# A change to a kernel

A Trainium2 kernel in Tile. Each change is traced through the code before it is run; then its result is given, and at the end why.

## The inputs

From the reference program:

~~~python
D_MODEL = 2048
BATCH = 1
SEQ = 512
DEPTH = 1
CHUNK = 64
N_META = 16
QB = 128
N_BUCKETS = 32
MAX_DISTANCE = 128
A_HEADS = 8
A_HEAD_DIM = 128
KV_RANK = 256
IDX_HEADS = 16
IDX_DIM = 64
TOPK_MAX = 256
B_HEADS = 8
B_QK_DIM = 64
B_V_DIM = 128
A_WIDTH = A_HEADS * A_HEAD_DIM
B_WIDTH = B_HEADS * B_V_DIM
IN_SIZES = (A_WIDTH, KV_RANK, A_WIDTH, IDX_HEADS * IDX_DIM, IDX_DIM, IDX_HEADS,
            2 * B_HEADS * B_QK_DIM, 2 * B_HEADS * B_QK_DIM, B_WIDTH, B_WIDTH,
            D_MODEL, D_MODEL)
IN_WIDTH = (3 * A_WIDTH + KV_RANK + IDX_HEADS * IDX_DIM + IDX_DIM + IDX_HEADS
            - A_WIDTH + 4 * B_HEADS * B_QK_DIM + 2 * B_WIDTH + 2 * D_MODEL)
EPS = 1e-6
kernel_name = "chunk_causal_dsa_diffattn_gated_hybrid"
_drawn_inputs = setup_inputs
def setup_inputs(seed: int = 0) -> dict:
    key = jax.random.key(seed)
    ks = jax.random.split(key, 18)
    f32 = jnp.float32
    nrm = lambda k, shape, s: jax.random.normal(k, shape, f32) * s
    L = DEPTH
    return {
        "x": nrm(ks[0], (BATCH, SEQ, D_MODEL), 1.0),
        "meta_tokens": nrm(ks[1], (N_META, D_MODEL), 1.0),
        "rel_bias": nrm(ks[2], (N_BUCKETS, A_HEADS + B_HEADS), 0.5),
        "pre_norm_w": 1.0 + nrm(ks[3], (L, D_MODEL), 0.02),
        "w_in": nrm(ks[4], (L, D_MODEL, IN_WIDTH), D_MODEL ** -0.5),
        "kv_norm_w": 1.0 + nrm(ks[5], (L, KV_RANK), 0.02),
        "w_uk": nrm(ks[6], (L, KV_RANK, A_HEADS, A_HEAD_DIM), KV_RANK ** -0.5),
        "w_uv": nrm(ks[7], (L, KV_RANK, A_HEADS, A_HEAD_DIM), KV_RANK ** -0.5),
        "idx_k_norm_w": 1.0 + nrm(ks[8], (L, IDX_DIM), 0.02),
        "idx_k_norm_b": nrm(ks[9], (L, IDX_DIM), 0.02),
        "diff_lambda": nrm(ks[10], (L, 4, B_QK_DIM), 0.1),
        "diff_subln_w": 1.0 + nrm(ks[11], (L, B_V_DIM), 0.02),
        "w_o_a": nrm(ks[12], (L, A_WIDTH, D_MODEL), A_WIDTH ** -0.5),
        "w_o_b": nrm(ks[13], (L, B_WIDTH, D_MODEL), B_WIDTH ** -0.5),
        "w_out": nrm(ks[14], (L, D_MODEL, D_MODEL), D_MODEL ** -0.5),
        "post_norm_w": 1.0 + nrm(ks[15], (L, D_MODEL), 0.02),
    }
def setup_inputs(seed=0):
    import zlib
    import numpy as np
    out = dict(_drawn_inputs(seed))
    spreads = {}
    factors = {'kv_norm_w': 8.0,
     'idx_k_norm_w': 4.185,
     'idx_k_norm_b': 4.735,
     'diff_subln_w': 3.893,
     'post_norm_w': 3.881}
    for name, (base, spread) in spreads.items():
        noise = np.random.default_rng([zlib.crc32(name.encode()), seed]).standard_normal(out[name].shape)
        drawn = base * np.exp(spread * noise) if base else spread * noise
        out[name] = __import__('jax').numpy.asarray(drawn.astype(out[name].dtype))
    for name, factor in factors.items():
        out[name] = (out[name] * factor).astype(out[name].dtype)
    return out
~~~

## The kernel

This version passes the check below. Parts that the changes do not touch are left out, as marked.

~~~python
from contextlib import ExitStack
import numpy as np
import concourse.bass as bass
# ... lines 4 to 9 stand in the diff
F16 = mybir.dt.float16
BF16 = mybir.dt.bfloat16
I32 = mybir.dt.int32
AF = mybir.ActivationFunctionType
ALU = mybir.AluOpType
AX = mybir.AxisListType
PSUM = bass.MemoryType.PSUM
P = 128
D = 2048
KT = D // P
NM = 16
SEQ = 512
T = NM + SEQ
TH = T // 2
NH = 8
NIH = 16
NB = SEQ // P
NKB = [NM + P * (b + 1) for b in range(NB)]
# ... lines 28 to 34 left out
NF = 656
# ... lines 36 to 41 left out
TILES = ([("ckv", j, OFF_CKV + P * j) for j in range(2)] + [("ik", 0, OFF_IK)]
         + [("iq", j, OFF_IQ + P * j) for j in range(8)]
         + [(n, h, o + P * h) for h in range(NH)
            for n, o in (("qb", OFF_QB), ("kb", OFF_KB), ("vb", OFF_VB))]
         + [("qa", h, OFF_QA + P * h) for h in range(NH)]
         + [("za", h, OFF_ZA + P * h) for h in range(NH)]
# ... lines 48 to 55 stand in the diff
TIDX = {(n, j): i - NFIRST for i, (n, j, _) in enumerate(TILES)}
def f32(ap):
    return ap.bitcast(F32)
@with_exitstack
def layer_kernel(ctx, tc, xt_d, xn_d, cols_d, w0_d, wi_d, wkv_d, wo_d, wout_d, lam_d, post_d,
                 oh_d, rb_d, out_d):
    nc = tc.nc
    fscr = nc.dram_tensor("bias_by_distance", [NIH, NF], F32, kind="Internal")
    frep = nc.dram_tensor("bias_rows", [NIH, P, NF], F32, kind="Internal")
    HB = [P, 512]
    uscr = [nc.dram_tensor(f"u{k}_f32", HB, F32, kind="Internal").ap() for k in range(KT)]
    oscr = [nc.dram_tensor(f"o{i}_f32", HB, F32, kind="Internal").ap() for i in range(2 * NH)]
    gscr = [nc.dram_tensor(f"og{i}_f32", HB, F32, kind="Internal").ap() for i in range(2 * NH)]
    sscr = [[nc.dram_tensor(f"sg{a}_{c}", HB, F32, kind="Internal").ap() for c in range(KT)] for a in range(2)]
    tscr = [nc.dram_tensor(f"wout_t{i + 1}", [8, P, 1024], F32, kind="Internal").ap() for i in range(4)]
    msq = nc.dram_tensor("o_sumsq", [NH, 512], F32, kind="Internal").ap()
    rsq = nc.dram_tensor("o_rstd", [NH, 512], F32, kind="Internal").ap()
    const = ctx.enter_context(tc.tile_pool(name="const", bufs=1))
    wpool = ctx.enter_context(tc.tile_pool(name="wpool", bufs=2))
    opool = ctx.enter_context(tc.tile_pool(name="opool", bufs=1))
    upool = ctx.enter_context(tc.tile_pool(name="upool", bufs=1))
    ps = ctx.enter_context(tc.tile_pool(name="ps", bufs=4, space=PSUM))
    ident = const.tile([P, P], F32, name="ident")
    make_identity(nc, ident)
    ones = const.tile([P, P], F32, name="ones")
    nc.vector.memset(ones, 1.0)
    eps = const.tile([P, 1], F32, name="eps")
    nc.vector.memset(eps, EPS)
    cols = const.tile([P, 21], F32, name="cols")
# ... lines 85 to 94 stand in the diff
    uH, uL = [None] * KT, [None] * KT
    def psum():
        return ps.tile([P, 512], F32, tag="a", name="acc")
    def squares(src, dst):
        junk = wpool.tile([P, 1024], BF16, tag="junk", name="junk", bufs=1)
        n = 1
        for x in src.shape[1:]:
            n *= x
# ... lines 103 to 122 stand in the diff
        if slots is not None:
            return split_parts(raw, slots)
        hi = wpool.tile(shape, F32R, tag="hi", name="hi", bufs=2)
        nc.scalar.copy(hi, raw)
        lo = wpool.tile(shape, F32R, tag="lo", name="lo", bufs=2)
        nc.vector.tensor_sub(lo, raw, f32(hi))
        return hi, lo
    def split_parts(raw, slots):
        parts = [pool.tile([P, 512], F32R, tag=tag, name="wt") for pool, tag in slots]
        for i in range(2):
            nc.scalar.copy(parts[i], raw[:, i, :])
            nc.vector.tensor_sub(parts[2 + i], raw[:, i, :], f32(parts[i]))
        return parts[:2], parts[2:]
# ... lines 136 to 154 stand in the diff
            k = slice(8 * hf, 8 * hf + 8)
            split16(self.hi[:, k], self.lo[:, k], self.raw[hf], self.s)
    units = {"todo": [], "now": [], "use": None}
    def advance(hf):
        q = units["now"]
        if hf == 0:
# ... lines 161 to 190 stand in the diff
            e = q[state["pos"]]
            spare = state["spare"][e[2] % 2] if e[0] == "out" and e[2] % 4 >= 2 else None
            state["ready"].append((e[:3],) + convert(e[3], e[4], spare))
            state["pos"] += 1
    def weights(n, j, hf):
        prefetch(4 if n == "out" else 2)
        key, hi, lo = state["ready"].pop(0)
        assert key == (n, j, hf), (key, (n, j, hf))
        return hi, lo
    wt = {"next": 0, "loaded": []}
    def wt_load(pool, tags):
        k, n = divmod(wt["next"], 2)
        wt["next"] += 1
        t = []
        for tag, (ci, di) in zip(tags, ((0, 0), (0, 1), (1, 0), (1, 1))):
            t.append(pool.tile(HB, F32, tag=tag, name="wt"))
            d = nc.sync.dma_start(t[-1], wout_d[ci, di, k, :, 512 * n:512 * n + 512])
            tc.keep_in_program_order(d)
        wt["loaded"].append((k, n, t))
# ... lines 210 to 218 left out
    def proj_iq(j):
        acc = psum()
        for hf in range(2):
            hi, lo = weights("iq", j, hf)
            for k in range(8):
                kk = 8 * hf + k
# ... lines 225 to 227 left out
    def proj_q(n, j):
        acc = psum()
        for hf in range(2):
            w = advance(hf)
            assert w.key == (n, j)
            for kk in range(8 * hf, 8 * hf + 8):
                mm3(acc, w.hi[:, kk], w.lo[:, kk], uH[kk][:, NM:T], uL[kk][:, NM:T],
                    kk == 0, kk == KT - 1)
            yield acc, w.un
    def proj_kv(n, j):
        acc = [psum(), psum()]
        for hf in range(2):
# ... lines 240 to 248 left out
        nc.scalar.activation(dst, ssq, AF.Sqrt, bias=eps, scale=1.0 / n)
# ... lines 250 to 253 left out
    keep = attn.enter_context(tc.tile_pool(name="keep", bufs=1))
    SC = [keep.tile([P, NKB[b]], F32, name=f"sc{b}") for b in range(NB)]
# ... lines 256 to 270 left out
    prep = ExitStack()
    pp = prep.enter_context(tc.tile_pool(name="prep", bufs=1))
    xT = [opool.tile([P, T], F32, tag=f"o{k}", name=f"x{k}") for k in range(KT)]
    def first_weights(kp, c0, c1):
        raw = wpool.tile([P, 2, 3 * P], F32, tag="raw", name="raw3", bufs=4)[:, :, :c1 - c0]
# ... lines 276 to 333 left out
    for r in range(2):
        c = wide_f32(12 + r, "ckv")
        nc.vector.tensor_mul(split2(c), halves(pc[r]), split2(rstd))
        ckv.append(c)
    nat = pp.tile([P, NB + 1, P], F32, name="nat")
    ikn = nat[:, :, :64]
    st = pp.tile([P, NB + 1], F32, name="st")
    stb = st.unsqueeze(2).to_broadcast([P, NB + 1, 64])
    sqc = pp.tile([P, T], F32, tag="sq", name="sqc", bufs=3)
    sqd = pp.tile([P, T], F32, tag="sq", name="sqd", bufs=3)
    rkv = wide_f32(10, "rkv")
    def side0():
        pa, pb = psum(), psum()
        for b in range(NB):
            nc.tensor.transpose(pa[:, b * P:(b + 1) * P], ikT[:, NM + b * P:NM + (b + 1) * P], ident)
        nc.tensor.transpose(pb[:NM, :P], ikT[:, :NM], ident)
        nc.gpsimd.memset(nat[:, NB, :], 0.0)
        nc.vector.tensor_copy(nat[:, :NB, :].rearrange("p a b -> p (a b)"), pa)
        nc.scalar.copy(nat[:NM, NB, :], pb[:NM, :P])
        nc.vector.tensor_scalar(iwn, nat[:, :NB, 64:80], IW_SCALE, None, op0=ALU.mult)
# ... lines 354 to 360 stand in the diff
        for d in (64, 0):
            nc.vector.tensor_tensor(nat[:, :, d:d + 64], ikn, stb, ALU.mult)
    def side1():
        lg = lgt()
        for b in range(NB):
            nc.tensor.transpose(lg[:, 0, b * P:(b + 1) * P], nat[:, b, :], ident)
        nc.tensor.transpose(lg[:, 1, :P], nat[:, NB, :], ident)
        nc.scalar.activation(ikT[:, NM:T], lg[:, 0, :], AF.Identity, scale=cols[:, 18:19], bias=cols[:, 19:20])
        nc.scalar.activation(ikT[:, :NM], lg[:, 1, :NM], AF.Identity, scale=cols[:, 18:19], bias=cols[:, 19:20])
        nc.scalar.copy(IKH, ikT)
        nc.vector.tensor_sub(IKL, ikT, f32(IKH))
        nc.scalar.activation(sqc, ckv[0], AF.Square)
        nc.scalar.activation(sqd, ckv[1], AF.Square)
        nc.gpsimd.tensor_add(sqc, sqc, sqd)
    def side2():
        pk = lgt()
        for t in range(2):
            nc.tensor.matmul(pk[:, t, :TH], ones, sqc[:, t * TH:(t + 1) * TH], start=True, stop=True)
        nc.scalar.activation(split2(rkv), halves(pk), AF.Sqrt, bias=eps, scale=1.0 / 256)
        nc.vector.reciprocal(rkv, rkv)
        for r in range(2):
            nc.vector.scalar_tensor_tensor(ckv[r], ckv[r], cols[:, 16 + r:17 + r], rkv,
                                           op0=ALU.mult, op1=ALU.mult)
# ... lines 384 to 413 stand in the diff
        u = upool.tile([P, 2, T], F16, tag=f"u{k}", name=f"u{k}")
        uH[k], uL[k] = u[:, 0], u[:, 1]
        split16(uH[k], uL[k], xT[k], gs[:, k:k + 1])
    piq = [psum(), psum()]
    nxt = [first_weights(kp, 3 * P, 5 * P) for kp in range(2)]
    for kp in range(KT // 2):
        hi, lo = nxt.pop(0)
        if kp + 2 < KT // 2:
            nxt.append(first_weights(kp + 2, 3 * P, 5 * P))
# ... lines 423 to 426 left out
        if kp == 1:
            u_scale()
        if kp == 2:
            side0()
        if kp == 5:
# ... lines 432 to 442 stand in the diff
    nc.scalar.activation(ldot, ldot, AF.Exp)
    nlam = pp.tile([P, 1], F32, name="nlam")
    nc.vector.tensor_sub(nlam, ldot[:, 1:2], ldot[:, 0:1])
    nc.vector.tensor_scalar(nlam, nlam, -LAM_INIT, None, op0=ALU.add)
    nc.vector.memset(pscale[:, 0:1], 1.0)
    nc.vector.tensor_copy(pscale[:, 1:2], nlam)
    prep.close()
    def stack64(psrc, scale, qpool, tag, bufs):
        q1 = qpool.tile([P, 512], F32R, tag=tag, name="q1", bufs=bufs)
        q2 = qpool.tile([P, 512], F32R, tag=tag, name="q2", bufs=bufs)
        a, b = (scale, scale) if isinstance(scale, float) else (scale[:64], scale[64:])
        nc.scalar.activation(q1[:64], psrc[:64], AF.Copy, scale=a)
        nc.scalar.activation(q2[64:], psrc[64:], AF.Copy, scale=b)
        nc.vector.scalar_tensor_tensor(q1[64:], psrc[:64], a, f32(q1[:64]),
                                       op0=ALU.mult, op1=ALU.subtract)
        nc.vector.scalar_tensor_tensor(q2[:64], psrc[64:], b, f32(q2[64:]),
                                       op0=ALU.mult, op1=ALU.subtract)
# ... lines 460 to 489 left out
    for j in range(8):
        if j < 2:
            acc = piq[j]
        else:
            for acc in proj_iq(j):
                for _ in range(NORMAL.pop(0)):
                    normalise(KN.pop(0))
                scores(*pend.pop(0))
            if j == 6:
                first_units([(n, h) for h in range(NH) for n in ("qb", "kb", "vb")]
                            + [("qa", h) for h in range(NH)] + [("za", h) for h in range(NDIRECT)])
            for h in BIAS_ORDER[:3] if j < 7 else BIAS_ORDER:
                nc.sync.dma_start(frep.ap()[h], bass.AP(tensor=fscr, offset=h * NF, ap=[[0, P], [1, NF]]))
            del BIAS_ORDER[:3]
        q1, q2 = stack64(acc, 1.0, ip, "qs", 6)
        pend += [(q1, 2 * j), (q2, 2 * j + 1)]
    for p_ in pend:
        scores(*p_)
# ... lines 508 to 513 stand in the diff
    ap_ = attn.enter_context(tc.tile_pool(name="attn", bufs=1))
    def topk_ops():
        for b in range(NB):
            n = NKB[b]
            yield lambda b=b, n=n: nc.vector.memset(SC[b][:64, n - 64:n], DENIED)
            full, rest = divmod(TOPK, 8)
            for r in range(full + (rest > 0)):
                def rnd(b=b, r=r):
                    m8 = ap_.tile([P, 8], F32, tag="mx", name="m8", bufs=MXB)
                    nc.vector.max(m8, SC[b])
# ... lines 524 to 526 left out
                    nc.vector.match_replace(SC[b], m8, SC[b], TAKEN)
                yield rnd
            yield lambda b=b: nc.vector.tensor_scalar(SC[b], SC[b], -3.0e38, NEG, op0=ALU.is_gt, op1=ALU.mult)
# ... lines 530 to 534 left out
        for _ in range(n):
# ... lines 536 to 555 left out
    def softmax(srcs, bias, dst, mx, z):
        at = 0
# ... lines 558 to 567 left out
        nc.scalar.activation(dst, dst, AF.Exp, bias=mx, accum_out=z)
    def p_tiles():
        return [ap_.tile([P, NKB[b]], F32, tag=f"pr{b}", name=f"pr{b}") for b in range(NB)]
    def pv_steps(pr, VH, VL, VM, done):
        def tpose(out, b, s):
            nc.tensor.transpose(out, pr[b][:, s], ident)
        def tr():
            groups = [[(3, 3), (0, 0), (0, 1), (0, 2)], [(0, 3), (1, 1), (1, 2), (1, 3)],
                      [(2, 2), (2, 3)]]
            at = 1
            for g in groups:
# ... lines 579 to 581 left out
                src = pt[:, :len(g) * P]
# ... lines 583 to 602 left out
    def b_attend(h, q, kk, vt):
        q1, q2 = q
        Vn = {}
        pr = p_tiles()
# ... lines 607 to 619 left out
        def blk(b):
# ... lines 621 to 624 left out
            dst = [pr[b], ap_.tile([P, T], F32, tag="p2", name="p2", bufs=4)[:, :n]]
            for m, qm in ((0, q1), (1, q2)):
                qs = qm[:, b * P:(b + 1) * P]
                src = []
                for s in [slice(0, NLB[b])] if b < 3 else [slice(0, TH), slice(TH, T)]:
                    lg = bank1()
                    mm2(lg[:, :s.stop - s.start], qs, kk[m][0][:, s], kk[m][1][:, s])
                    src.append(lg[:, :n if b < 3 else TH])
                softmax(src, gb, dst[m], mx[:, 2 * m:2 * m + 2], z[:, m:m + 1])
            nc.vector.reciprocal(z, z)
            nc.vector.tensor_mul(z, z, pscale)
            nc.vector.tensor_scalar(dst[0], dst[0], z[:, 0:1], None, op0=ALU.mult)
            nc.vector.scalar_tensor_tensor(dst[0], dst[1], z[:, 1:2], dst[0], op0=ALU.mult, op1=ALU.add)
        def done(o):
            ob = opool.tile(HB, F32, tag=f"o{h % 2}", name="ob")
            nc.scalar.copy(ob, o)
            nc.sync.dma_start(oscr[NH + h], ob)
            sq = opool.tile(HB, F32, tag=f"o{2 + h % 2}", name="sqo")
            nc.scalar.activation(sq, ob, AF.Square)
            pm = psum()
            nc.tensor.matmul(pm[:1], ones[:, :1], sq, start=True, stop=True)
            row = opool.tile(HB, F32, tag=f"o{4 + h % 2}", name="row")
            nc.scalar.copy(row[:1], pm[:1])
            nc.sync.dma_start(msq[h:h + 1], row[:1])
        def vsel(key):
            return lambda kt: Vn[key][:, kt, :]
# ... lines 651 to 669 stand in the diff
        for i, n in enumerate(("wuk", "wuv")):
            raw = ap_.tile([P, 2, 256], F32, tag="raw2", name="raw2", bufs=2)
            nc.sync.dma_start(raw, wkv_d[j, :, i])
            hi, lo = [ap_.tile([P, 2, 256], F32R, tag=n + x, name=n + x) for x in "hl"]
            nc.scalar.copy(hi, raw)
            nc.vector.tensor_sub(lo, raw, f32(hi))
            small[n, j] = hi, lo
    def a_keys(j):
        hi, lo = small.pop(("wuk", j))
        ks = []
        for i in range(2):
            kh = ap_.tile([P, T], F32R, tag="kk", name="kah", bufs=6)
            kl = ap_.tile([P, T], F32R, tag="kk", name="kal", bufs=6)
            for t in range(2):
                s = slice(TH * t, TH * t + TH)
                acc = psum()
                for r in range(2):
                    mm3(acc[:, :TH], hi[:, r, i * P:(i + 1) * P], lo[:, r, i * P:(i + 1) * P],
# ... lines 688 to 710 left out
    def a_attend(h, q, kk, v):
        qh, ql = q
        kh, kl = kk
        pr = p_tiles()
        g = bias_tile(h)
        def blk(b):
            mx = ap_.tile([P, 8], F32, tag="mx", name="mx", bufs=MXB)
            n = NKB[b]
            gm = ap_.tile([P, T], F32, tag="p2", name="gm", bufs=4)
# ... lines 720 to 722 left out
            src = []
# ... lines 724 to 740 left out
        for _ in range(n):
            if pending:
                pending.pop(0)()
    for h in range(NH):
        for acc, un in proj_q("qb", h):
            step(2 if len(pending) == 7 else 1)
            run_topk(TK.pop(0))
        q = stack64(acc, un, ap_, "q", 4)
        for i in range(2 if h else 0):
            wt_load(opool, [f"o{6 + 4 * ((h + i) % 2) + x}" for x in range(4)])
        for acc, un in proj_kv("kb", h):
            step()
            run_topk(TK.pop(0))
        kk = kstack(acc, un)
        if h == NH - 1:
# ... lines 756 to 758 left out
        for acc, un in proj_kv("vb", h):
            step()
            run_topk(TK.pop(0))
        vt = ap_.tile([P, T], F32, tag="vt", name="vt", bufs=1)
        for t in range(2):
            nc.scalar.activation(vt[:, t * TH:(t + 1) * TH], acc[t][:, :TH], AF.Copy, scale=un)
# ... lines 765 to 776 stand in the diff
        nc.vector.tensor_sub(tt[1], ub[:, 256:], tt[0])
        nc.gpsimd.tensor_sub(tt[3], ub[:, :256], tt[1])
        for i, t in ((0, t0), (2, t1)):
            hl = opool.tile([P, 2, 512], F16, tag=f"o{2 * k + i // 2}", name="tu")
            nc.scalar.copy(hl[:, 0], t)
# ... lines 782 to 789 stand in the diff
        step(len(pending) - 2)
        for acc, un in proj_q("qa", h):
            step()
        una = wpool.tile([P, 1], F32, tag="una", name="una", bufs=2)
        nc.vector.tensor_scalar(una, un, A_SCALE, None, op0=ALU.mult)
        qh = ap_.tile([P, 512], F32R, tag="q", name="qh", bufs=4)
        ql = ap_.tile([P, 512], F32R, tag="q", name="ql", bufs=4)
        nc.scalar.activation(qh, acc, AF.Copy, scale=una)
        nc.vector.scalar_tensor_tensor(ql, acc, una, f32(qh), op0=ALU.mult, op1=ALU.subtract)
        if h % 2 == 0:
            vs = a_values(h // 2)
# ... lines 801 to 808 stand in the diff
        for acc, un in proj_q("za", h):
            step()
        early.append((acc, un))
    attn.close()
    ps2 = ctx.enter_context(tc.tile_pool(name="ps2", bufs=4, space=PSUM))
    FACT = {1: ("A11", "B11"), 2: ("A12", "B21"), 3: ("S4", "B22"), 4: ("A22", "T4"),
            5: ("S1", "T1"), 6: ("S2", "T2"), 7: ("S3", "T3")}
    cnt = {"bank": 0, "conv": 0}
    def bank():
        pp_, tag = ((ps2, "b"), (ps, "a"))[cnt["bank"] % 2]
        cnt["bank"] += 1
        return pp_.tile([P, 512], F32, tag=tag, name="acc")
    class Pair:
        CHAIN = {1: "x", 6: "x", 7: "x", 4: "x", 5: "z", 3: "z", 2: "y"}
        def __init__(self, pool, load, con):
            self.pool, self.load, self.con = pool, load, con
# ... lines 825 to 835 stand in the diff
        def mm(self, i):
            c = self.CHAIN[i]
            if c not in self.bank:
                self.bank[c] = bank()[:, :256]
                first = True
            else:
                first = False
            acc = self.bank[c]
            hi, lo = self.w[FACT[i][0]]
            for k in range(8):
                bH, bL = u_opnd(FACT[i][1], k)
                last = k == 7 and i in (4, 3, 2)
                for x, (a, b) in enumerate(((hi, bH), (hi, bL), (lo, bH))):
                    nc.tensor.matmul(acc, a[:, k, :], b, start=first and k == 0 and x == 0,
                                     stop=last and x == 2, skip_group_check=True)
            v = self.v
            if i in (1, 5, 6):
                nc.scalar.copy(self.q(i), acc)
            elif i == 2:
                self.con.tiles()
                nc.vector.tensor_add(self.con.r[0][:, :256], acc, v[1])
            elif i == 7:
                nc.vector.tensor_add(self.con.r[1][:, 256:], acc, v[5])
            elif i == 3:
                nc.vector.tensor_add(self.con.r[0][:, 256:], acc, v[6])
                r = self.con.r[0]
                nc.scalar.activation(r, r, self.con.func, scale=self.un)
                self.con.end(0)
            elif i == 4:
                r = self.con.r[1]
# ... lines 866 to 898 stand in the diff
    def wide(nm, bufs=5):
        return zp.tile(HB, F32, tag="r", name=nm, bufs=bufs)
    rv = zp.tile([P, 32], F32, name="rv")
    nc.sync.dma_start(rv, msq.rearrange("h (a b) -> (h a) b", b=32))
    rstd_cols(rv, rv, P)
    nc.sync.dma_start(rsq.rearrange("h (a b) -> (h a) b", b=32), rv)
    def load_o(i):
        o = wide("o")
        nc.sync.dma_start(o, oscr[i])
        if i >= NH:
            r = wide("rb")
            nc.sync.dma_start(r, bass.AP(tensor=rsq.tensor, offset=rsq.offset + (i - NH) * 512,
# ... lines 911 to 917 stand in the diff
        else:
            nc.vector.scalar_tensor_tensor(sz, o, gsub, sz, op0=ALU.mult, op1=ALU.mult)
        squares(sz, ogq[:, i:i + 1])
        nc.sync.dma_start(gscr[i], sz)
    def u_opnd(bn, k):
        if bn[0] == "T":
# ... lines 924 to 934 stand in the diff
            split16(*pr.w[nm], pr.r[nm], pr.s)
        return prep
    def summed(nm, eng, x, op, y, tag):
        def prep(pr):
            t = zp.tile([P, 8, P], F32, tag=tag, name=nm)
            eng.tensor_tensor(t, pr.r[x], pr.r[y], op)
            pr.r[nm] = t
        return prep
    def chain(*fs):
        def prep(pr):
            for f in fs:
                f(pr)
        return prep
    PREP = {1: direct("A11"), 2: direct("A12"), 4: direct("A22"),
            5: chain(summed("S1", nc.vector, "A21", ALU.add, "A22", "s1"), direct("S1")),
            6: chain(summed("S2", nc.vector, "S1", ALU.subtract, "A11", "s2"), direct("S2")),
            7: chain(summed("S3", nc.vector, "A11", ALU.subtract, "A21", "s34"), direct("S3")),
            3: chain(summed("S4", nc.vector, "A12", ALU.subtract, "S2", "s34"), direct("S4"))}
# ... lines 953 to 960 stand in the diff
    class Gate:
        def __init__(self, func, end, begin=None):
            self.func, self.begin, self.end = func, begin, lambda x: end(x, self)
        def tiles(self):
            self.r = wide("r0"), wide("r1")
            if self.begin is not None:
                self.o = self.begin()
    pairs = []
    for i in list(range(NDIRECT, NH, 2)) + list(range(NH, 2 * NH, 2)):
        def end(x, d, i=i):
            gate_o(i + x, d.o[x], d.r[x])
        n, c0 = ("za", i) if i < NH else ("zb", i - NH)
        pairs.append(Pair(lambda: zp, u_loader(n, c0), Gate(AF.Silu, end, lambda i=i: [load_o(i), load_o(i + 1)])))
    for c in range(0, KT, 2):
        for ab, n in enumerate(("ga", "gb")):
# ... lines 976 to 1006 stand in the diff
                hl = ogs[i][0].tile([P, 2, 512], F16, tag=ogs[i][1], name="og")
                split16(hl[:, 0], hl[:, 1], g[:, y], OGS[i // NH][:, 0:1])
                OG[i] = (hl[:, 0], hl[:, 1])
    wo_todo = [(c, ab) for c in range(KT) for ab in range(2)]
    wo_now = []
    def wo_load():
        if wo_todo:
# ... lines 1014 to 1028 stand in the diff
    def wo_start():
        for _ in range(3):
            wo_load()
# ... lines 1032 to 1039 stand in the diff
    yg = ExitStack()
    yp = yg.enter_context(tc.tile_pool(name="yp", bufs=1))
    def load_sg(c):
        t = []
        for ab in range(2):
            t.append(yp.tile(HB, F32, tag="sg", name="sg", bufs=6))
            nc.sync.dma_start(t[ab], sscr[ab][c])
# ... lines 1047 to 1051 left out
    def mix_sums(k):
        lo, hi = mixf[k], mixf[k + 8]
        a11, a21, a12, a22 = lo[:, :256], lo[:, 256:], hi[:, :256], hi[:, 256:]
        sa, sb = [e[0].tile([P, 512], F32, tag=e[1], name="sm") for e in (xp[k], xp[8 + k])]
        s1, s2, s3, s4 = sa[:, :256], sa[:, 256:], sb[:, :256], sb[:, 256:]
        nc.vector.tensor_add(s1, a21, a22)
# ... lines 1058 to 1063 left out
        for _ in range(min(n, len(mtodo))):
# ... lines 1065 to 1077 left out
        for ab in range(2):
# ... lines 1079 to 1115 left out
        nc.scalar.activation(junk, c, AF.Square, accum_out=ss[:, b, n:n + 1])
# ... lines 1117 to 1182 left out
        accs = [[pool.tile([P, 512], F32, tag=tag, name="acc") for _ in range(2)] for _ in range(2)]
# ... lines 1184 to 1210 left out
def _layout(inp):
    a = {k: np.asarray(v) for k, v in inp.items()}
    f = np.float32
    stream = np.concatenate([a["meta_tokens"], a["x"][0]], axis=0)
# ... lines 1215 to 1225 left out
    for i, (n, _, c0) in enumerate(TILES[NFIRST:]):
# ... lines 1227 to 1241 left out
def kernel(**inputs):
# ... lines 1243 to 1249 left out
    for name in _INS:
        arr = np.ascontiguousarray(laid[name])
        arrays[f"in_{name}_dram"] = arr
        args.append(nc.dram_tensor(f"in_{name}_dram", arr.shape, _mybir.dt.from_np(arr.dtype),
                                   kind="ExternalInput").ap())
    for i, (shape, dtype) in enumerate(_OUTS):
        dt = _mybir.dt.from_np(np.dtype(dtype))
        args.append(nc.dram_tensor(f"out_{i}_dram", shape, dt, kind="ExternalOutput").ap())
# ... lines 1258 to 1261 left out
~~~

## The check

Each version is built for the chip and then run in the instruction-level simulator with its race detector on. The run must end, and the outputs must be finite and agree with the reference within bounds. A version can fail by a data race, a semaphore race, a deadlock, NaN or inf, wrong values, a read of memory that it has not written, or a refusal by the build. The simulator fills memory that was never written with NaN and refuses most reads of bytes that still belong to an earlier tile. Tile gives a tile its slot at its first write; tiles of one tag take their slots in the order in which the code first writes them, while other ready work may be reordered; a deadlock over slots is found when the kernel is built.

## Change 1, to the kernel above

~~~diff
--- before.py
+++ after.py
@@ -4,6 +4,7 @@
 import concourse.tile as tile
 from concourse import mybir
 from concourse.masks import make_identity
+from concourse import bass_isa
 from concourse._compat import with_exitstack
 F32 = mybir.dt.float32
 F32R = mybir.dt.float32r
@@ -48,8 +49,8 @@
          + [("zb", h, OFF_ZB + P * h) for h in range(NH)]
          + [(n, c, o + P * c) for c in range(KT) for n, o in (("ga", OFF_GA), ("gb", OFF_GB))])
 NFIRST = 5
-BOUND = 2.0 ** -28
-UBOUND = 2.0 ** -15
+EXP1 = 2.0 ** 23
+SFIELD, UFIELD = 203.0, 51.0
 MBUF = 10
 NDIRECT = 4
 OUT_ORDER = (1, 2, 6, 7, 5, 3, 4)
@@ -85,10 +86,6 @@
     nc.scalar.dma_start(cols, cols_d)
     gsub = const.tile([P, 1], F32, name="gsub")
     nc.vector.tensor_scalar(gsub, cols[:, 20:21], 1.0 - LAM_INIT, None, op0=ALU.mult)
-    bsum = const.tile([P, P], BF16, name="bsum")
-    nc.vector.memset(bsum, BOUND)
-    usum = const.tile([P, P], BF16, name="usum")
-    nc.vector.memset(usum, UBOUND)
     pscale = const.tile([P, 2], F32, name="pscale")
     gs = const.tile([P, KT], F32, name="gs")
     uexp = const.tile([P, 2], F32, name="uexp")
@@ -103,20 +100,25 @@
         j = junk[:, :n]
         if len(src.shape) == 3:
             j = j.rearrange("p (a b) -> p a b", a=src.shape[1])
-        with nc.allow_low_precision("a bound on the largest element"):
-            nc.scalar.activation(j, src, AF.Square, accum_out=dst)
-    def power_of_two(ssq, n, exps, mat, bank_):
-        r = bank_()
-        for i in range(n):
-            nc.tensor.matmul(r[:, :1], mat, ssq[:, i:i + 1], start=i == 0, stop=i == n - 1)
-        e = wpool.tile([P, 4], I32, tag="exp", name="exp", bufs=3)
-        nc.vector.tensor_scalar(e[:, 0:1], r[:, :1].bitcast(I32), 24, None, op0=ALU.logical_shift_right)
-        nc.vector.tensor_scalar(e[:, 1:2], e[:, 0:1], -1.0, 189.0, op0=ALU.mult, op1=ALU.add)
-        nc.vector.tensor_scalar(e[:, 2:3], e[:, 0:1], exps, None, op0=ALU.add)
+        nc.scalar.activation(j, src, AF.Square, accum_out=dst)
+    def over_rows(ssq):
+        r = wpool.tile([P, 16], F32, tag="rows", name="rows", bufs=4)[:, :ssq.shape[1]]
+        nc.gpsimd.partition_all_reduce(r, ssq, P, bass_isa.ReduceOp.max)
+        return r
+    def power_of_two(r, exps):
+        e = wpool.tile([P, 2], F32, tag="exp", name="exp", bufs=3)
+        if r.shape[1] > 1:
+            nc.vector.tensor_reduce(e[:, 0:1], r, AX.X, ALU.max)
+            r = e[:, 0:1]
+        t = e[:, 1:2].bitcast(I32)
+        nc.vector.tensor_scalar(t, r.bitcast(I32), 24, 23, op0=ALU.logical_shift_right, op1=ALU.logical_shift_left)
         sc = wpool.tile([P, 2], I32, tag="scale", name="scale", bufs=6)
-        nc.vector.tensor_scalar(sc, e[:, 1:3], 23, None, op0=ALU.logical_shift_left)
+        nc.vector.tensor_scalar(sc[:, 0:1], t, -1.0, SFIELD * EXP1, op0=ALU.mult, op1=ALU.add)
+        nc.vector.tensor_scalar(sc[:, 1:2], t, exps, None, op0=ALU.add)
         f = sc.bitcast(F32)
         return f[:, 0:1], f[:, 1:2]
+    def exps_with(dst, un, less=0.0):
+        nc.vector.tensor_scalar(dst, un.bitcast(I32), (UFIELD - 127.0 - less) * EXP1, None, op0=ALU.add)
     def convert(src, shape, slots=None):
         raw = (wpool if slots is None else state["rawpool"]).tile(shape, F32, tag="raw", name="raw", bufs=4 if slots is None else 2)
         nc.sync.dma_start(raw, src)
@@ -136,19 +138,24 @@
     def split16(hi, lo, src, s):
         nc.scalar.activation(hi, src, AF.Copy, scale=s)
         nc.vector.scalar_tensor_tensor(lo, src, s, hi, op0=ALU.mult, op1=ALU.subtract)
+    def raw_tile():
+        state["raws"] += 1
+        if state["raws"] % 3 == 0 and "rawx" in state:
+            return state["rawx"].tile([P, 8, P], F32, tag="rawx", name="raw", bufs=2)
+        return wpool.tile([P, 8, P], F32, tag="raw", name="raw", bufs=4)
     class Unit:
         def __init__(self, n, j):
-            self.key, self.raw, self.s = (n, j), [], None
+            self.key, self.raw = (n, j), []
+            self.ssq = wpool.tile([P, 2], F32, tag="ssq", name="ssq", bufs=4)
             for hf in range(2):
-                self.raw.append(wpool.tile([P, 8, P], F32, tag="raw", name="raw", bufs=4))
+                self.raw.append(raw_tile())
                 nc.sync.dma_start(self.raw[-1], wi_d[TIDX[n, j], :, 8 * hf:8 * hf + 8, :])
-        def bound(self):
-            self.ssq = wpool.tile([P, 4], BF16, tag="ssq", name="ssq", bufs=4)
-            for hf in range(2):
-                squares(self.raw[hf], self.ssq[:, hf:hf + 1])
+        def bound(self, hf):
+            squares(self.raw[hf], self.ssq[:, hf:hf + 1])
+            if hf == 1:
+                self.rows = over_rows(self.ssq)
         def scale(self):
-            self.s, self.un = power_of_two(self.ssq, 2, uexp[:, 1:2] if self.key[0] == "qb" else uexp[:, 0:1],
-                                           bsum, psum)
+            self.s, self.un = power_of_two(self.rows, uexp[:, 1:2] if self.key[0] == "qb" else uexp[:, 0:1])
             self.hi = wpool.tile([P, KT, P], F16, tag="hi", name="hi", bufs=2)
             self.lo = wpool.tile([P, KT, P], F16, tag="lo", name="lo", bufs=2)
         def split(self, hf):
@@ -161,30 +168,28 @@
             units["use"] = q.pop(0)
             if q:
                 q[0].scale()
-                q[0].split(0)
-            if units["todo"]:
-                q.append(Unit(*units["todo"].pop(0)))
-        else:
-            if q:
-                q[0].split(1)
-            if len(q) > 1:
-                q[1].bound()
+        if q:
+            q[0].split(hf)
+        if len(q) > 1:
+            q[1].bound(hf)
+        if hf == 0 and units["todo"]:
+            q.append(Unit(*units["todo"].pop(0)))
         return units["use"]
     def first_units(todo):
         units["todo"] = list(todo)
-        a = Unit(*units["todo"].pop(0))
-        a.bound()
-        units["now"] = [a, Unit(*units["todo"].pop(0))]
+        a, b, c = units["now"] = [Unit(*units["todo"].pop(0)) for _ in range(3)]
+        for u in (a, b):
+            u.bound(0)
+            u.bound(1)
         a.scale()
         a.split(0)
         a.split(1)
-        units["now"][1].bound()
     stream = [("iq", j, hf, wi_d[TIDX["iq", j], :, 8 * hf:8 * hf + 8, :], [P, 8, P])
               for j in range(2, 8) for hf in range(2)]
     wsrc = {1: wout_d[0, 0], 2: wout_d[1, 0], 3: wout_d[1, 1], 4: tscr[3], 5: tscr[0], 6: tscr[1], 7: tscr[2]}
     ystream = [("out", i, k, wsrc[i][k].rearrange("p (a b) -> p a b", a=2), [P, 2, 512])
                 for i in OUT_ORDER for k in range(8)]
-    state = {"pos": 0, "ready": [], "stream": stream}
+    state = {"raws": 0, "pos": 0, "ready": [], "stream": stream}
     def prefetch(n):
         q = state["stream"]
         while len(state["ready"]) < n and state["pos"] < len(q):
@@ -354,7 +359,7 @@
         nc.vector.tensor_reduce(st, ikn, AX.X, ALU.add)
         nc.vector.tensor_scalar(st, st, 1.0 / 64, None, op0=ALU.mult)
         nc.vector.tensor_tensor(ikn, ikn, stb, ALU.subtract)
-        sqi = pp.tile([P, NB + 1, 64], F32, name="sqi")
+        sqi = SC[3][:, :(NB + 1) * 64].rearrange("p (a b) -> p a b", b=64)
         nc.vector.tensor_mul(sqi, ikn, ikn)
         nc.vector.tensor_reduce(st, sqi, AX.X, ALU.add)
         rstd_cols(st, st, 64)
@@ -384,30 +389,25 @@
             nc.scalar.copy(ckH[r], ckv[r])
             nc.vector.tensor_sub(ckL[r], ckv[r], f32(ckH[r]))
     def bias_rows():
-        oh = pp.tile([32, NF], F32, name="oh")
-        nc.scalar.dma_start(oh, oh_d)
-        rb = pp.tile([32, NIH], F32, name="rb")
+        oh = [SC[2 + t][:32, :NF // 2] for t in range(2)]
+        rb = SC[1][:32, :NIH]
         nc.scalar.dma_start(rb, rb_d)
         pf = lgt()
         for t in range(2):
-            nc.tensor.matmul(pf[:NIH, t, :NF // 2], rb, oh[:, t * NF // 2:(t + 1) * NF // 2],
-                             start=True, stop=True)
+            nc.scalar.dma_start(oh[t], oh_d[:, t * NF // 2:(t + 1) * NF // 2])
+            nc.tensor.matmul(pf[:NIH, t, :NF // 2], rb, oh[t], start=True, stop=True)
         fsb = pp.tile([NIH, NF], F32, name="fsb")
         nc.vector.tensor_copy(split2(fsb), pf[:NIH, :, :NF // 2])
         nc.scalar.dma_start(fscr.ap(), fsb)
     def u_scale():
-        g2 = pp.tile([P, KT], BF16, name="g2")
-        gsum = pp.tile([P, 1], BF16, name="gsum")
-        with nc.allow_low_precision("a bound on the largest element"):
-            nc.scalar.activation(g2, cols[:, :KT], AF.Square, accum_out=gsum)
-        zero = pp.tile([P, 1], F32, name="zero")
-        nc.vector.memset(zero, 65.0)
-        s, un = power_of_two(gsum, 1, zero, usum, psum)
+        g2 = pp.tile([P, KT], F32, name="g2")
+        gsum = pp.tile([P, 1], F32, name="gsum")
+        nc.scalar.activation(g2, cols[:, :KT], AF.Square, accum_out=gsum)
+        nc.vector.tensor_scalar(gsum, gsum, 4.0 * D, None, op0=ALU.mult)
+        s, un = power_of_two(over_rows(gsum), UFIELD * EXP1)
         nc.vector.tensor_scalar(gs, cols[:, :KT], s, None, op0=ALU.mult)
-        ue = pp.tile([P, 1], I32, name="ue")
-        nc.vector.tensor_scalar(ue, un.bitcast(I32), 23, None, op0=ALU.logical_shift_right)
-        nc.vector.tensor_scalar(uexp[:, 0:1], ue, 65.0 - 127.0, None, op0=ALU.add)
-        nc.vector.tensor_scalar(uexp[:, 1:2], ue, 65.0 - 127.0 - 3.0, None, op0=ALU.add)
+        exps_with(uexp[:, 0:1], un)
+        exps_with(uexp[:, 1:2], un, 3.0)
     def normalise(k):
         (nc.vector if k % 5 == 0 else nc.gpsimd).tensor_mul(xT[k], xT[k], rstd)
         nc.scalar.dma_start(uscr[k], xT[k][:, NM:T])
@@ -432,11 +432,11 @@
             bias_rows()
     side1()
     side2()
-    lamb = pp.tile([P, 4, 64], F32, name="lamb")
-    nc.scalar.dma_start(lamb.rearrange("p a b -> p (a b)"),
+    lamb = SC[1][:, :256].rearrange("p (a b) -> p a b", b=64)
+    nc.scalar.dma_start(SC[1][:, :256],
                         bass.AP(tensor=lam_d.tensor, offset=lam_d.offset, ap=[[0, P], [1, 256]]))
     ldot = pp.tile([P, 2], F32, name="ldot")
-    lj = pp.tile([P, 64], F32, name="lj")
+    lj = SC[0][:, :64]
     for i in range(2):
         nc.vector.tensor_tensor_reduce(lj, lamb[:, 2 * i, :], lamb[:, 2 * i + 1, :], 1.0, 0.0,
                                        ALU.mult, ALU.add, ldot[:, i:i + 1])
@@ -508,6 +508,8 @@
     idx.close()
     xg.close()
     lgs.close()
+    rawx = ExitStack()
+    state["rawx"] = rawx.enter_context(tc.tile_pool(name="rawx", bufs=1, side="right"))
     lg1 = attn.enter_context(tc.tile_pool(name="lg1", bufs=4, space=PSUM))
     def bank1():
         return lg1.tile([P, 512], F32, tag="s", name="s")
@@ -651,19 +653,16 @@
         return ([vprep] + [lambda b=b: blk(b) for b in range(NB)]
                 + pv_steps(pr, vsel("h"), vsel("l"), lambda: VS[h % 4], done))
     def kstack(acc, un):
-        out = []
-        for m in range(2):
-            hs, os_ = slice(64 * m, 64 * m + 64), slice(64 - 64 * m, 128 - 64 * m)
-            kh = ap_.tile([P, T], F32R, tag="kk", name="kh", bufs=6)
-            kl = ap_.tile([P, T], F32R, tag="kk", name="kl", bufs=6)
-            for t in range(2):
-                s = slice(TH * t, TH * t + TH)
+        out = [[ap_.tile([P, T], F32R, tag="kk", name=n, bufs=6) for n in ("kh", "kl")] for _ in range(2)]
+        for t in range(2):
+            s = slice(TH * t, TH * t + TH)
+            for m, (kh, kl) in enumerate(out):
+                hs, os_ = slice(64 * m, 64 * m + 64), slice(64 - 64 * m, 128 - 64 * m)
                 nc.scalar.activation(kh[hs, s], acc[t][hs, :TH], AF.Copy, scale=un[hs])
                 nc.scalar.activation(kh[os_, s], acc[t][hs, :TH], AF.Copy, scale=un[hs])
                 for d in (hs, os_):
                     nc.vector.scalar_tensor_tensor(kl[d, s], acc[t][hs, :TH], un[hs], f32(kh[hs, s]),
                                                    op0=ALU.mult, op1=ALU.subtract)
-            out.append((kh, kl))
         return out
     small = {}
     def small_weights(j):
@@ -765,12 +764,11 @@
         step(len(pending))
         pending = b_attend(h, q, kk, vt)
     TS = {}
-    def t_prep(k, stage):
-        ua, ub, t0, t1 = [stage(x) for x in ("ua", "ub", "ta", "tb")]
+    def t_prep(k, ua, ub, t0, t1):
         nc.sync.dma_start(ua, uscr[k])
         nc.sync.dma_start(ub, uscr[k + 8])
-        nc.scalar.activation(ua, ua, AF.Copy, scale=gs[:, k:k + 1])
-        nc.scalar.activation(ub, ub, AF.Copy, scale=gs[:, k + 8:k + 9])
+        nc.vector.tensor_scalar(ua, ua, gs[:, k:k + 1], None, op0=ALU.mult)
+        nc.vector.tensor_scalar(ub, ub, gs[:, k + 8:k + 9], None, op0=ALU.mult)
         tt = [t0[:, :256], t0[:, 256:], t1[:, :256], t1[:, 256:]]
         nc.vector.tensor_sub(tt[0], ua[:, 256:], ua[:, :256])
         nc.gpsimd.tensor_sub(tt[2], ub[:, 256:], ua[:, 256:])
@@ -782,8 +780,10 @@
             nc.vector.tensor_sub(hl[:, 1], t, hl[:, 0])
             for x in range(2):
                 TS[f"T{i + x + 1}", k] = [hl[:, y, 256 * x:256 * x + 256] for y in range(2)]
+    def t_stage(k):
+        o = [opool.tile(HB, F32, tag=f"o{x}", name="ts") for x in ([], [14, 15], [12, 13, 14, 15])[(k < 7) + (k < 6)]]
+        return o + [ap_.tile([P, T], F32, tag="p2", name="ts", bufs=4)[:, :512] for _ in range(4 - len(o))]
     run_topk(1000)
-    TEARLY = {3: 1, 4: 2, 5: 3}
     for h in range(NH):
         if h % 2 == 0:
             ks = a_keys(h // 2)
@@ -801,8 +801,8 @@
             if h < NH - 2:
                 small_weights(h // 2 + 1)
         pending = a_attend(h, (qh, ql), ks[h % 2], vs[h % 2])
-        if h in TEARLY:
-            t_prep(TEARLY[h], lambda nm: ap_.tile([P, T], F32, tag="p2", name=nm, bufs=4)[:, :512])
+        if h < NH - 1:
+            t_prep(h + 1, *t_stage(h + 1))
     step(len(pending) - 2)
     early = []
     for h in range(2):
@@ -825,11 +825,13 @@
             self.w, self.v, self.bank = {}, {}, {}
         def fetch(self):
             self.r = self.load()
-            self.ssq = wpool.tile([P, 4], BF16, tag="ssq", name="ssq", bufs=4)
+            self.ssq = wpool.tile([P, 4], F32, tag="ssq4", name="ssq", bufs=3)
         def bound(self, x):
             squares(self.r[QUADS[x]], self.ssq[:, x:x + 1])
+            if x == 3:
+                self.rows = over_rows(self.ssq)
         def scale(self):
-            self.s, self.un = power_of_two(self.ssq, 4, uexp[:, 0:1], bsum, bank)
+            self.s, self.un = power_of_two(self.rows, uexp[:, 0:1])
         def q(self, nm):
             self.v[nm] = self.pool().tile([P, 256], F32, tag="q", name=f"q{nm}", bufs=5)
             return self.v[nm]
@@ -866,33 +868,39 @@
                 nc.scalar.activation(r[:, 256:], r[:, 256:], self.con.func, scale=self.un)
                 nc.scalar.activation(r[:, :256], acc, self.con.func, scale=self.un)
                 self.con.end(1)
-    ORDER = (1, 5, 6, 2, 7, 3, 4)
-    QUADS = ("A11", "A21", "A22", "A12")
-    def run_pairs(pairs, hooks=None, ahead=3):
-        todo = [(pr, i) for pr in pairs for i in ORDER]
-        def prep(n):
-            if n < len(todo):
-                PREP[todo[n][1]](todo[n][0])
-        for x in range(2):
-            pairs[x].fetch()
-        for x in range(4):
-            pairs[0].bound(x)
-        pairs[0].scale()
-        for n in range(ahead):
-            prep(n)
-        for n, (pr, i) in enumerate(todo):
-            x, g = divmod(n, 7)
-            if g == 4:
-                if x + 1 < len(pairs):
-                    pairs[x + 1].scale()
-                if x + 2 < len(pairs):
-                    pairs[x + 2].fetch()
-            prep(n + ahead)
-            if g < 4 and x + 1 < len(pairs):
-                pairs[x + 1].bound(g)
-            for f in (hooks or {}).get(n - len(todo), ()):
-                f()
-            pr.mm(i)
+    QUADS = ("A11", "A21", "A12", "A22")
+    FIRST, ORDER = (1, 2, 5, 6, 3, 7), (1, 5, 0, 6, 2, 3, 7)
+    class Run:
+        def __init__(self, pairs, ahead=3):
+            self.pairs, self.ahead = pairs, ahead
+            self.todo = [(0, i) for i in FIRST]
+            for x in range(1, len(pairs)):
+                self.todo += [(x, i) if i else (x - 1, 4) for i in ORDER]
+            self.todo.append((len(pairs) - 1, 4))
+            self.begin = {x: self.todo.index((x, 1)) for x in range(len(pairs))}
+            self.at = {}
+            for x in range(len(pairs)):
+                b = self.begin[x]
+                if x >= 2:
+                    self.at.setdefault(self.begin[x - 1] - 2, []).append(pairs[x].fetch)
+                if x >= 1:
+                    for y in range(4):
+                        self.at.setdefault(b - 8 + y, []).append(lambda x=x, y=y: pairs[x].bound(y))
+                    self.at.setdefault(b - 4, []).append(pairs[x].scale)
+        def prep(self, n):
+            if n < len(self.todo):
+                PREP[self.todo[n][1]](self.pairs[self.todo[n][0]])
+        def run(self, hooks=None):
+            for n in range(-2, 0):
+                for f in self.at.get(n, ()):
+                    f()
+            for n, (x, i) in enumerate(self.todo):
+                for f in self.at.get(n, ()):
+                    f()
+                self.prep(n + self.ahead)
+                for f in (hooks or {}).get(n - len(self.todo), ()):
+                    f()
+                self.pairs[x].mm(i)
     ogpool = ctx.enter_context(tc.tile_pool(name="ogpool", bufs=1))
     zg = ExitStack()
     zp = zg.enter_context(tc.tile_pool(name="zp", bufs=1))
@@ -911,7 +919,7 @@
                                          ap=[[0, P], [1, 512]]))
             nc.gpsimd.tensor_mul(o, o, r)
         return o
-    ogq = zp.tile([P, 2 * NH], BF16, name="ogq")
+    ogq = zp.tile([P, 2 * NH], F32, name="ogq")
     def gate_o(i, o, sz):
         if i < NH:
             nc.vector.tensor_mul(sz, sz, o)
@@ -924,11 +932,6 @@
             return TS[bn, k]
         kk, c = {"B11": (k, 0), "B21": (k + 8, 0), "B22": (k + 8, 256)}[bn]
         return uH[kk][:, NM + c:NM + c + 256], uL[kk][:, NM + c:NM + c + 256]
-    tk = [4, 5, 6, 7, 0]
-    for h in range(2, NDIRECT):
-        for acc, un in proj_q("za", h):
-            t_prep(tk.pop(0), wide)
-        early.append((acc, un))
     def direct(nm):
         def prep(pr):
             pr.w[nm] = [zp.tile([P, 8, P], F16, tag=x, name=x, bufs=5) for x in ("wh", "wl")]
@@ -953,8 +956,9 @@
     def u_loader(n, c0):
         def load():
             r = {}
-            for x, (nm, c, hf) in enumerate((("A11", c0, 0), ("A21", c0 + 1, 0), ("A22", c0 + 1, 1), ("A12", c0, 1))):
-                r[nm] = (wpool if x < 2 else zp).tile([P, 8, P], F32, tag="raw", name="raw", bufs=4)
+            for nm, c, hf in (("A11", c0, 0), ("A21", c0 + 1, 0), ("A12", c0, 1), ("A22", c0 + 1, 1)):
+                r[nm] = zp.tile([P, 8, P], F32, tag="a22", name="raw", bufs=3) if nm == "A22" else \
+                    raw_tile()
                 nc.sync.dma_start(r[nm], wi_d[TIDX[n, c], :, 8 * hf:8 * hf + 8, :])
             return r
         return load
@@ -976,31 +980,42 @@
             def end(x, d, c=c, ab=ab):
                 nc.scalar.dma_start(sscr[ab][c + x], d.r[x])
             pairs.append(Pair(lambda: zp, u_loader(n, c), Gate(AF.Sigmoid, end)))
-    for k in tk:
-        t_prep(k, wide)
-    for h in range(NDIRECT):
+    zg_run = Run(pairs)
+    def gate_direct(h):
         o = load_o(h)
         sz = wide("sz")
         nc.scalar.activation(sz, early[h][0], AF.Silu, scale=early[h][1])
         gate_o(h, o, sz)
+    t_prep(0, *[wide("ts") for _ in range(4)])
+    for h in range(2, NDIRECT):
+        for hf, (acc, un) in enumerate(proj_q("za", h)):
+            if h == 2:
+                pairs[hf].fetch()
+                gate_direct(hf)
+            elif hf == 0:
+                for y in range(4):
+                    pairs[0].bound(y)
+            else:
+                pairs[0].scale()
+                for n in range(zg_run.ahead):
+                    zg_run.prep(n)
+        early.append((acc, un))
+    for h in range(2, NDIRECT):
+        gate_direct(h)
     uk = [(upool, f"u{k}") for k in range(KT)]
     op = [(opool, f"o{k}") for k in range(KT)]
     ogs = [(ogpool, f"og{k}") for k in range(KT)]
     OG, OGS = {}, {}
     def og_scale():
         for ab in range(2):
-            zero = const.tile([P, 1], F32, name=f"zero{ab}")
-            nc.vector.memset(zero, 65.0)
-            s, un = power_of_two(ogq[:, ab * NH:ab * NH + NH], NH, zero, bsum, bank)
+            s, un = power_of_two(over_rows(ogq[:, ab * NH:ab * NH + NH]), UFIELD * EXP1)
             keep2 = const.tile([P, 2], F32, name=f"ogscale{ab}")
             nc.vector.tensor_copy(keep2[:, 0:1], s)
-            ue = wpool.tile([P, 1], I32, tag="ue", name="ue")
-            nc.vector.tensor_scalar(ue, un.bitcast(I32), 23, None, op0=ALU.logical_shift_right)
-            nc.vector.tensor_scalar(keep2[:, 1:2], ue, 65.0 - 127.0, None, op0=ALU.add)
+            exps_with(keep2[:, 1:2], un)
             OGS[ab] = keep2
     def early_og(x0, x1):
         for x in range(x0, x1, 2):
-            g = zp.tile([P, 2, 512], F32, tag="raw", name="og2", bufs=4)
+            g = zp.tile([P, 2, 512], F32, tag="a22", name="og2", bufs=3)
             for y in range(2):
                 i = x + y
                 nc.sync.dma_start(g[:, y], gscr[i])
@@ -1014,15 +1029,16 @@
             c, ab = wo_todo.pop(0)
             raw = wpool.tile([P, 8, P], F32, tag="raw", name="raw", bufs=4)
             nc.sync.dma_start(raw, wo_d[ab, c])
-            ssq = wpool.tile([P, 4], BF16, tag="ssq", name="ssq", bufs=4)
+            ssq = wpool.tile([P, 2], F32, tag="ssq", name="ssq", bufs=4)[:, :1]
             wo_now.append([(c, ab), raw, ssq, None])
     def wo_bound(x):
         if len(wo_now) > x:
-            squares(wo_now[x][1], wo_now[x][2][:, 0:1])
+            squares(wo_now[x][1], wo_now[x][2])
+            wo_now[x][2] = over_rows(wo_now[x][2])
     def wo_split(x):
         if len(wo_now) > x:
             (c, ab), raw, ssq, _ = wo_now[x]
-            s, un = power_of_two(ssq, 1, OGS[ab][:, 1:2], bsum, bank)
+            s, un = power_of_two(ssq, OGS[ab][:, 1:2])
             hl = [wpool.tile([P, 8, P], F16, tag=x, name=x, bufs=2) for x in ("hi", "lo")]
             split16(*hl, raw, s)
             wo_now[x][3] = hl + [un]
@@ -1032,8 +1048,9 @@
         wo_bound(0)
         wo_bound(1)
         wo_split(0)
-    run_pairs(pairs, hooks={-30: [og_scale], -5: [lambda: early_og(0, 8)], -3: [wo_start, lambda: early_og(8, 16)]})
+    zg_run.run(hooks={-30: [og_scale], -5: [lambda: early_og(0, 8)], -3: [wo_start, lambda: early_og(8, 16)]})
     zg.close()
+    rawx.close()
     xpool = ctx.enter_context(tc.tile_pool(name="xpool", bufs=1))
     mp = ctx.enter_context(tc.tile_pool(name="mp", bufs=1))
     xp = [(xpool, f"x{k}") for k in range(KT)]
~~~

### Trace

1. Hunks, in order.
   - Imports `bass_isa`.
   - Constants: `BOUND`/`UBOUND` give way to `EXP1`, `SFIELD`, `UFIELD`. The tiles `bsum` and `usum` go.
   - `squares` writes F32 sums. `over_rows` (tag `rows`, 4 bufs) does a GpSimd max over partitions. `power_of_two` loses its PSUM bank and matmul, and its tag `exp` becomes F32 [P,2].
   - `Unit`: `raw_tile` (tag `raw`, or every third one tag `rawx`), F32 `ssq`, `bound(hf)`.
   - `advance` and `first_units`: three units are created at once, and the order of split, bound and load changes.
   - Scratch for `sqi`, `oh`, `rb`, `lamb` and `lj` moves into `SC[0..3]`. `u_scale` is rewritten.
   - A `rawx` pool opens after `lgs.close()`. The `kstack` loops are swapped.
   - `t_prep`, `t_stage`: staging in `o12..o15` and `p2`.
   - `Pair`, `Run`: new order of products, tags `ssq4` and `a22`.
   - Direct gates, `og_scale`, `wo_*` and `rawx.close()` move or are adapted.

2. Scale arithmetic. The new `t` is (bits>>24)<<23, a multiple of 2^23 no larger than 127·2^23, so fp32 holds it exactly. The old bound was multiplied by 2^-28, which lowers the half exponent by 14: 189+14 = 203 and 65-14 = 51, the new fields. For `u_scale`, 4·D = 2^13 and 2^13·2^-28 = 2^-15, the old `UBOUND`. `uexp` adds (51-127)·2^23 to `un`'s bits. With e about 63 for weights and 72 for u, the product field is 63+72-25 = 110, a normal float. Can fp16 overflow when a maximum over rows replaces a sum over rows? The largest element is at most the root of the greatest row sum, below 2^(e-62.5); times 2^(76-e) that is below 2^13.5, under 65504. This closes.

3. Operands of the new instructions. `partition_all_reduce` reads and writes SBUF F32 on GpSimd, with no PSUM operand. Cross-partition reduction is that engine's work by the Trainium skill's GPSIMD page. Both shifts of `t` are raw-bit operations on a 32-bit lane, and the add in `sc[:, 1:2]` takes F32 `uexp`, F32 `OGS[ab][:, 1:2]` or a float immediate, with int32 output of exact multiples. `e[:, 0:1]` is written by the reduction before it is read. Closes.

4. Scratch in `SC`. Widths are `NKB` = 144, 272, 400, 528. `sqi` needs 5·64 = 320 of 528. `oh` halves are 328 in 400 and 528. `rb` takes 16 of 272, `lamb` 256 of 272, and `lj` 64 of 144. Each use writes before it reads, and a later overwrite of the same tile is a dependency that Tile follows. Closes.

5. `first_units`, trip by trip. It runs in the `iq` loop at `j == 6`, before `state["rawx"]` exists, so each `raw_tile()` takes
   `return wpool.tile([P, 8, P], F32, tag="raw", name="raw", bufs=4)`.
   The line `a, b, c = units["now"] = [Unit(*units["todo"].pop(0)) for _ in range(3)]` writes six raws: a0, a1, b0, b1, c0, c1. Tag `raw` has four slots. c0 and c1 therefore wait for two releases. Is that already a cycle? `a.bound`, `a.scale` and `a.split` need only a0, a1 and tiles of other tags, so `a.split(0)` and `a.split(1)` can run although their code follows c's loads, and a0 and a1 are freed. c0 and c1 then land. That part closes: after it the four slots hold b0, b1, c0, c1.

6. When is b0 freed? The last reader of b0 is `b.split(0)`. It is not in `first_units`, which splits only `a`. It is reached from `advance(0)` of the first `proj_q("qb", 0)`: `units["use"] = q.pop(0)`, then `q[0].scale()` and `q[0].split(hf)` with q[0] = b. That code comes after the whole `iq` loop.

7. Does anything between these two points need a `raw` slot? The `iq` stream does: `convert` takes `tag="raw"` from `wpool` with 4 bufs when `slots` is None. `stream` has 12 entries, (2,0) to (7,1). `weights` calls `prefetch(2)` and pops one.
   - `weights("iq", 6, 0)`: ready holds (6,0) and (6,1); after the pop, (6,1).
   - `weights("iq", 6, 1)`: ready is filled with (7,0); after the pop, (7,0).
   - `first_units` runs here, with (7,1) not yet converted.
   - `weights("iq", 7, 0)`: `prefetch(2)` converts (7,1), whose `raw` is first written after c1.

   An extra prefetch earlier would be drained by the ten pops for j = 2..6, since a top-up happens only below two. The printed loop body has no other call of `prefetch`. The body of `scores` is left out.

8. Can (7,1) get its slot? The tag's order puts it after c1. The slots then hold b0, b1, c0, c1, and c0 and c1 are split later still than b. So raw(7,1) waits for `b.split`.

9. Can `b.split` go ahead of the code order and free it? It writes `self.hi` from `wpool`, tag `hi`, bufs 2. The conversion of (7,1) also writes `hi = wpool.tile(shape, F32R, tag="hi", name="hi", bufs=2)`. The order of first writes of this tag is hi(7,0), a.hi, hi(7,1), b.hi. Tiles of one tag are first written in code order, so b.hi comes after hi(7,1). `nc.scalar.copy(hi, raw)` for (7,1) needs raw(7,1). The cycle is:
   raw(7,1) waits for the release of b0 or b1; that release waits for `b.split`; b.hi waits for hi(7,1); hi(7,1) waits for raw(7,1). Tag `lo` closes the same cycle.

10. Did the old code have it? Its `first_units` made only a and b: a0, a1, b0, b1. After `a.split` two slots were free, so raw(7,1) took one. The third unit was made in `advance(0)`, after the `iq` loop. The count differs by exactly the two raws of c, so the old order gives no such cycle. The `rawx` pool does not help: it opens after `lgs.close()`, past the loop.

11. Remaining places. In steady state `advance` splits q[0], bounds q[1], then appends a unit; the new raws wait for splits that come earlier in code or on the next half, with no stream in between. `kstack` fills the same four `kk` tiles, with `kh` still written before each `kl`. `Run`: `begin[1]` = 6, so bounds fall at -2..1 and the scale at 2, before `prep(6)` at n = 3. Product 4 of a pair comes third in its successor, after that pair's 6 and 7; `S4` is prepared after `S2`. `a22` has three buffers. No fault shows there. `rawx` is 2·4 KiB on the right side; the full SBUF total cannot be formed, as many allocations are left out.

12. Weighing. The cycle of steps 5 to 9 rests on the printed tag count (4 raws), on the printed prefetch of two, and on the order of first writes within a tag, so it holds on any schedule. It is found while slots are given out at build, before any value is computed. A lack of space is possible but has no line to support it. The forecast is a deadlock over slots of `raw` and `hi`, around the last `iq` half and unit b.

Verdict before the run: it deadlocks (chance of passing: 6 in 100).

### Result

The version deadlocked.

~~~text
DeadlockException: Deadlock detected!
Tile raw_1575 (needed by I-1576, InstDMACopy from kernel.py::124) is waiting for a slot of tag 'raw' (without tag= or offset=, a tile's tag is its name) of pool 'wpool' (bufs=4); all of that tag's slots are held by raw_1532, raw_1534, raw_1537, raw_1539.
If the tiles on a line above must be live at the same time, raise bufs= for their tag or give some of them another tag.
  line 1275, in kernel: with _tile.TileContext(nc) as tc:
~~~

## Trying a fix

Steps 5 to 9 found this fault. In the message, `raw_1532` to `raw_1539` hold all four slots of `raw` in `wpool`, as step 8 has b0, b1, c0 and c1. `raw_1575`, wanted by the DMA I-1576, is then the tile of (7,1).

~~~diff
--- before.py
+++ after.py
@@ -178,5 +178,5 @@
     def first_units(todo):
         units["todo"] = list(todo)
-        a, b, c = units["now"] = [Unit(*units["todo"].pop(0)) for _ in range(3)]
+        a, b = units["now"] = [Unit(*units["todo"].pop(0)) for _ in range(2)]
         for u in (a, b):
             u.bound(0)
@@ -511,4 +511,5 @@
     rawx = ExitStack()
     state["rawx"] = rawx.enter_context(tc.tile_pool(name="rawx", bufs=1, side="right"))
+    units["now"].append(Unit(*units["todo"].pop(0)))
     lg1 = attn.enter_context(tc.tile_pool(name="lg1", bufs=4, space=PSUM))
     def bank1():
~~~

Splitting a leaves two slots of `raw` for (7,1), which breaks the cycle. The third unit is still queued before the first `advance(0)`, so both its halves are bounded. Its second half is raw number 6 and now falls in `rawx`, within its two buffers; later numbering is unchanged. The main risk is a fault behind the deadlock: the space total, the nesting of the right-side pool, or an order in left-out lines. Chance of passing: 72 in 100.

The patched version passed the check.

The pass confirms that delaying the third unit removes the deadlock. It also shows that no fault of space, pool nesting or slot order hid behind it in this version. The patched version was not run on a chip. The patch cures the fault: it keeps three units ahead of the first `advance(0)` and only places the third unit's loads after the `iq` loop in the code. Appending that unit right after the `iq` loop, with both raws in `raw`, would break the same cycle; that was not tried.

## Why change 1 failed

The deciding rule is that tiles of one tag are first written in code order; it comes from the stated check, and the tag counts come from the code. Before the change, `first_units` made two units, so splitting the first left two slots for the last `iq` half. The third unit was made in `advance(0)`, after that loop.

On a chip. The build stops while the instructions are being ordered, so no program exists and nothing reaches a chip.

The trace in hindsight. The forecast was right, by the real cause. Steps 5 to 9 decided it, and they hold. Step 7 rested partly on the left-out body of `scores`. By the diff's line numbers, line 124 in the message is `nc.sync.dma_start(raw, src)` in `convert`, so the waiting tile is an `iq` half, and the pass with only the third unit moved bears this out. Step 11 could not form the SBUF total. The patched version keeps the `rawx` pool and passes, so space is settled for that version. Its scale arithmetic, the `SC` scratch and the order of `Run` also stand in the passing version.

To carry over. When a change allocates one more prefetched unit earlier, count the slots of its tag until that unit's first release, and include every other user of the tag whose code comes before that release. A shortage there is a deadlock only where the release in turn waits for the user that lacks a slot.
